# First feed-forward block: regrouping of the output-projection pieces, buffers for the last piece's output weights, and the engine for the pre-mixer normalisation scaling

A Trainium2 kernel in Tile, reviewed for correctness before it was run.

## The reference

~~~python
import jax, jax.numpy as jnp
from jax import lax
import numpy as np
D_MODEL = 1024
BATCH = 1
SEQ = 512
DEPTH = 1
GRID_W = 64
CTX_LEN = 256
ATT_HEADS = 8
ATT_KV_HEADS = 2
ATT_GROUP = ATT_HEADS // ATT_KV_HEADS
ATT_HEAD_DIM = 64
ATT_WIDTH = ATT_HEADS * ATT_HEAD_DIM
ATT_KV_WIDTH = ATT_KV_HEADS * ATT_HEAD_DIM
WINDOW = 128
BLOCK = 128
ROPE_BASE = 10000.0
HG_WIDTH = D_MODEL // 2
HG_EXPAND = 128
HG_HEADS = HG_WIDTH // HG_EXPAND
CHUNK = 64
D_FF = 2816
N_MOD = 9
IN_WIDTH = ATT_WIDTH + 2 * ATT_KV_WIDTH + 5 * HG_WIDTH + 2 * D_MODEL
EPS = 1e-6
NEG_INF = -1e30
kernel_name = 'hybrid_dit_gqa_hgrn2_macaron'
def rmsnorm(x, g):
    x32 = x.astype(jnp.float32)
    y = x32 * lax.rsqrt(jnp.mean(x32 * x32, axis=-1, keepdims=True) + EPS)
    return (y * g.astype(jnp.float32)).astype(x.dtype)
def swiglu(h, w_in, w_out):
    gate, up = jnp.split(h @ w_in, 2, axis=-1)
    return (jax.nn.silu(gate) * up) @ w_out
def ada_pre(z, g, shift, scale):
    return rmsnorm(z, g) * (1 + scale) + shift
def ada_post(z, y, g, gate, w):
    return z + w * gate * rmsnorm(y, g)
def rope_1d(x, pos):
    half = x.shape[-1] // 2
    freqs = ROPE_BASE ** (-jnp.arange(half, dtype=jnp.float32) / half)
    ang = pos.astype(jnp.float32)[:, None] * freqs[None, :]
    cos, sin = jnp.cos(ang).astype(x.dtype), jnp.sin(ang).astype(x.dtype)
    x1, x2 = x[..., :half], x[..., half:]
    return jnp.concatenate([x1 * cos - x2 * sin, x1 * sin + x2 * cos], axis=-1)
def rope_2d(x, row, col):
    h = x.shape[-1] // 2
    return jnp.concatenate([rope_1d(x[..., :h], row), rope_1d(x[..., h:], col)], axis=-1)
def split_in(p):
    sizes = (ATT_WIDTH, ATT_KV_WIDTH, ATT_KV_WIDTH, HG_WIDTH, HG_WIDTH, HG_WIDTH, HG_WIDTH, HG_WIDTH, D_MODEL, D_MODEL)
    points = [int(v) for v in np.cumsum(sizes)[:-1]]
    return jnp.split(p, points, axis=-1)
def q_heads(z):
    B, T, _ = z.shape
    return z.reshape(B, T, ATT_KV_HEADS, ATT_GROUP, ATT_HEAD_DIM).transpose(0, 2, 3, 1, 4)
def kv_heads(z):
    B, T, _ = z.shape
    return z.reshape(B, T, ATT_KV_HEADS, ATT_HEAD_DIM).transpose(0, 2, 1, 3)
def hg_heads(z):
    B, T, _ = z.shape
    return z.reshape(B, T, HG_HEADS, HG_EXPAND).transpose(0, 2, 1, 3)
def hg_merge(o):
    B, H, T, d = o.shape
    return o.transpose(0, 2, 1, 3).reshape(B, T, H * d)
def softmax_with_sink(logits, sink):
    sink_col = jnp.broadcast_to(sink, logits.shape[:-1] + (1,))
    p = jax.nn.softmax(jnp.concatenate([logits, sink_col], axis=-1), axis=-1)
    return p[..., :-1]
def window_attention(q, k, v, kc, vc, sink):
    B, KVH, G, T, hd = q.shape
    nb = T // BLOCK
    scale = hd ** -0.5
    qb = q.reshape(B, KVH, G, nb, BLOCK, hd)
    def band(z):
        zp = jnp.pad(z, ((0, 0), (0, 0), (BLOCK, BLOCK), (0, 0))).reshape(B, KVH, nb + 2, BLOCK, hd)
        return jnp.concatenate([zp[:, :, :nb], zp[:, :, 1:nb + 1], zp[:, :, 2:]], axis=3)
    kb, vb = band(k), band(v)
    blk = jnp.arange(nb)[:, None, None] * BLOCK
    qpos = blk + jnp.arange(BLOCK)[None, :, None]
    kpos = blk - BLOCK + jnp.arange(3 * BLOCK)[None, None, :]
    valid = (jnp.abs(kpos - qpos) <= WINDOW) & (kpos >= 0) & (kpos < T)
    s_band = jnp.einsum('bkgnqd,bknsd->bkgnqs', qb, kb).astype(jnp.float32) * scale
    s_band = jnp.where(valid, s_band, NEG_INF)
    s_ctx = jnp.einsum('bkgnqd,bksd->bkgnqs', qb, kc).astype(jnp.float32) * scale
    sink_b = sink.astype(jnp.float32).reshape(KVH, G)[None, :, :, None, None, None]
    p = softmax_with_sink(jnp.concatenate([s_band, s_ctx], axis=-1), sink_b).astype(v.dtype)
    o = (jnp.einsum('bkgnqs,bknsd->bkgnqd', p[..., :3 * BLOCK], vb)
         + jnp.einsum('bkgnqs,bksd->bkgnqd', p[..., 3 * BLOCK:], vc))
    return o.reshape(B, KVH, G, T, hd).transpose(0, 3, 1, 2, 4).reshape(B, T, KVH * G * hd)
def context_attention(qc, kc, vc, sink):
    B, KVH, G, L, hd = qc.shape
    s = jnp.einsum('bkgqd,bksd->bkgqs', qc, kc).astype(jnp.float32) * (hd ** -0.5)
    sink_b = sink.astype(jnp.float32).reshape(KVH, G)[None, :, :, None, None]
    p = softmax_with_sink(s, sink_b).astype(vc.dtype)
    o = jnp.einsum('bkgqs,bksd->bkgqd', p, vc)
    return o.transpose(0, 3, 1, 2, 4).reshape(B, L, KVH * G * hd)
def gated_scan(q, k, v, logf, s0):
    B, H, T, dk = q.shape
    dv = v.shape[-1]
    n = T // CHUNK
    def chunks(z):
        return jnp.moveaxis(z.reshape(B, H, n, CHUNK, z.shape[-1]), 2, 0)
    tril = jnp.tril(jnp.ones((CHUNK, CHUNK), dtype=bool))
    def step(S, inp):
        qc, kc, vc, lf = inp
        b = jnp.cumsum(lf, axis=-2)
        o_inter = jnp.einsum('bhtd,bhde->bhte', qc * jnp.exp(b), S)
        diff = b[:, :, :, None, :] - b[:, :, None, :, :]
        decay = jnp.where(tril[:, :, None], jnp.exp(jnp.minimum(diff, 0.0)), 0.0)
        scores = jnp.einsum('bhtsd,bhsd->bhts', qc[:, :, :, None, :] * decay, kc)
        o_intra = jnp.einsum('bhts,bhse->bhte', scores, vc)
        b_last = b[:, :, -1:, :]
        k_dec = kc * jnp.exp(b_last - b)
        S_new = jnp.exp(b_last[:, :, 0, :])[..., None] * S + jnp.einsum('bhsd,bhse->bhde', k_dec, vc)
        return S_new, o_inter + o_intra
    S_fin, o = lax.scan(step, s0, (chunks(q), chunks(k), chunks(v), chunks(logf)))
    return jnp.moveaxis(o, 0, 2).reshape(B, H, T, dv), S_fin
def hgrn_bidir(q, v, lf_f, k_f, lf_b, k_b, s0_f, s0_b):
    flip = lambda z: jnp.flip(z, axis=2)
    o_f, s_f = gated_scan(q, k_f, v, lf_f, s0_f)
    o_b, s_b = gated_scan(flip(q), flip(k_b), flip(v), flip(lf_b), s0_b)
    return o_f + flip(o_b), s_f, s_b
def hg_forget(z, lb):
    f = lb + (1.0 - lb) * jax.nn.sigmoid(z.astype(jnp.float32))
    return hg_heads(jnp.log(f)), hg_heads(1.0 - f)
def mixer(h, hc, w_in, sink, lb_f, lb_b, g_hnorm, w_o_attn, w_o_hgrn, w_out, need_ctx):
    B, T, _ = h.shape
    rows = T // GRID_W
    row = jnp.repeat(jnp.arange(rows, dtype=jnp.int32), GRID_W)
    col = jnp.tile(jnp.arange(GRID_W, dtype=jnp.int32), rows)
    f32 = jnp.float32
    aq, ak, av, hq, hff, hfb, hi, hg, ga, gh = split_in(h @ w_in)
    aqc, akc, avc, hqc, hffc, hfbc, hic, hgc, gac, ghc = split_in(hc @ w_in)
    q = rope_2d(q_heads(aq), row, col)
    k = rope_2d(kv_heads(ak), row, col)
    kc, vc = kv_heads(akc), kv_heads(avc)
    o_att = window_attention(q, k, kv_heads(av), kc, vc, sink)
    qhc = hg_heads(jax.nn.silu(hqc.astype(f32)))
    vhc = hg_heads(hic.astype(f32))
    lfc_f, kc_f = hg_forget(hffc, lb_f)
    lfc_b, kc_b = hg_forget(hfbc, lb_b)
    s0 = jnp.zeros((B, HG_HEADS, HG_EXPAND, HG_EXPAND), f32)
    o_hc, s_f, s_b = hgrn_bidir(qhc, vhc, lfc_f, kc_f, lfc_b, kc_b, s0, s0)
    qh = hg_heads(jax.nn.silu(hq.astype(f32)))
    vh = hg_heads(hi.astype(f32))
    lf_f, k_f = hg_forget(hff, lb_f)
    lf_b, k_b = hg_forget(hfb, lb_b)
    o_h, _, _ = hgrn_bidir(qh, vh, lf_f, k_f, lf_b, k_b, s_f, s_b)
    def readout(o, gate):
        return rmsnorm(hg_merge(o), g_hnorm).astype(gate.dtype) * jax.nn.silu(gate)
    def merge(o_a, o_r, g_a, g_r):
        return (jax.nn.sigmoid(g_a) * (o_a @ w_o_attn) + jax.nn.sigmoid(g_r) * (o_r @ w_o_hgrn)) @ w_out
    y = merge(o_att, readout(o_h, hg), ga, gh)
    if not need_ctx:
        return y, None
    o_attc = context_attention(q_heads(aqc), kc, vc, sink)
    yc = merge(o_attc, readout(o_hc, hgc), gac, ghc)
    return y, yc
def setup_inputs(seed: int = 0) -> dict:
    key = jax.random.key(seed)
    ks = jax.random.split(key, 20)
    f32 = jnp.float32
    def nrm(k, shape, scale):
        return jax.random.normal(k, shape, f32) * scale
    D = D_MODEL
    return {
        'x': nrm(ks[0], (BATCH, SEQ, D), 1.0),
        'c': nrm(ks[1], (BATCH, D), 1.0),
        'ctx': nrm(ks[2], (BATCH, CTX_LEN, D), 1.0),
        'c_ctx': nrm(ks[3], (D,), 1.0),
        'w_ada': nrm(ks[4], (DEPTH, D, N_MOD * D), 0.5 * D ** -0.5),
        'b_ada': nrm(ks[5], (DEPTH, N_MOD * D), 0.02),
        'norm_pre': 1.0 + nrm(ks[6], (DEPTH, 3, D), 0.02),
        'norm_post': 1.0 + nrm(ks[7], (DEPTH, 3, D), 0.02),
        'ffn1_w_in': nrm(ks[8], (DEPTH, D, 2 * D_FF), D ** -0.5),
        'ffn1_w_out': nrm(ks[9], (DEPTH, D_FF, D), D_FF ** -0.5),
        'ffn2_w_in': nrm(ks[10], (DEPTH, D, 2 * D_FF), D ** -0.5),
        'ffn2_w_out': nrm(ks[11], (DEPTH, D_FF, D), D_FF ** -0.5),
        'mix_w_in': nrm(ks[12], (DEPTH, D, IN_WIDTH), D ** -0.5),
        'attn_sink': nrm(ks[13], (DEPTH, ATT_HEADS), 0.5),
        'hgrn_lb_fwd': nrm(ks[14], (DEPTH + 1, HG_WIDTH), 0.5),
        'hgrn_lb_bwd': nrm(ks[15], (DEPTH + 1, HG_WIDTH), 0.5),
        'hgrn_norm': 1.0 + nrm(ks[16], (DEPTH, HG_WIDTH), 0.02),
        'w_o_attn': nrm(ks[17], (DEPTH, ATT_WIDTH, D), ATT_WIDTH ** -0.5),
        'w_o_hgrn': nrm(ks[18], (DEPTH, HG_WIDTH, D), HG_WIDTH ** -0.5),
        'w_out': nrm(ks[19], (DEPTH, D, D), D ** -0.5),
    }
def reference(x, c, ctx, c_ctx, w_ada, b_ada, norm_pre, norm_post, ffn1_w_in, ffn1_w_out,
              ffn2_w_in, ffn2_w_out, mix_w_in, attn_sink, hgrn_lb_fwd, hgrn_lb_bwd, hgrn_norm,
              w_o_attn, w_o_hgrn, w_out):
    B, T, D = x.shape
    lb_f_all = jnp.cumsum(jax.nn.softmax(hgrn_lb_fwd.astype(jnp.float32), axis=0), axis=0)
    lb_b_all = jnp.cumsum(jax.nn.softmax(hgrn_lb_bwd.astype(jnp.float32), axis=0), axis=0)
    xc = ctx
    for l in range(DEPTH):
        need_ctx = l < DEPTH - 1
        mod = (jax.nn.silu(c) @ w_ada[l] + b_ada[l]).reshape(B, N_MOD, 1, D)
        mod_c = (jax.nn.silu(c_ctx) @ w_ada[l] + b_ada[l]).reshape(N_MOD, D)
        m = [mod[:, j] for j in range(N_MOD)]
        mc = [mod_c[j] for j in range(N_MOD)]
        h = ada_pre(x, norm_pre[l, 0], m[0], m[1])
        x = ada_post(x, swiglu(h, ffn1_w_in[l], ffn1_w_out[l]), norm_post[l, 0], m[2], 0.5)
        hc = ada_pre(xc, norm_pre[l, 0], mc[0], mc[1])
        xc = ada_post(xc, swiglu(hc, ffn1_w_in[l], ffn1_w_out[l]), norm_post[l, 0], mc[2], 0.5)
        h = ada_pre(x, norm_pre[l, 1], m[3], m[4])
        hc = ada_pre(xc, norm_pre[l, 1], mc[3], mc[4])
        y, yc = mixer(h, hc, mix_w_in[l], attn_sink[l], lb_f_all[l], lb_b_all[l], hgrn_norm[l],
                      w_o_attn[l], w_o_hgrn[l], w_out[l], need_ctx)
        x = ada_post(x, y, norm_post[l, 1], m[5], 1.0)
        h = ada_pre(x, norm_pre[l, 2], m[6], m[7])
        x = ada_post(x, swiglu(h, ffn2_w_in[l], ffn2_w_out[l]), norm_post[l, 2], m[8], 0.5)
        if need_ctx:
            xc = ada_post(xc, yc, norm_post[l, 1], mc[5], 1.0)
            hc = ada_pre(xc, norm_pre[l, 2], mc[6], mc[7])
            xc = ada_post(xc, swiglu(hc, ffn2_w_in[l], ffn2_w_out[l]), norm_post[l, 2], mc[8], 0.5)
    return x
_drawn_inputs = setup_inputs
def setup_inputs(seed=0):
    import zlib
    import numpy as np
    out = dict(_drawn_inputs(seed))
    spreads = {}
    factors = {'norm_pre': 5.931,
     'norm_post': 7.179,
     'attn_sink': 8.0,
     'hgrn_lb_fwd': 7.203,
     'hgrn_lb_bwd': 7.337,
     'hgrn_norm': 8.0}
    for name, (base, spread) in spreads.items():
        noise = np.random.default_rng([zlib.crc32(name.encode()), seed]).standard_normal(out[name].shape)
        drawn = base * np.exp(spread * noise) if base else spread * noise
        out[name] = __import__('jax').numpy.asarray(drawn.astype(out[name].dtype))
    for name, factor in factors.items():
        out[name] = (out[name] * factor).astype(out[name].dtype)
    return out
~~~

## The kernel before

This version passed the check below.

Parts that the change does not touch are left out, as marked.

~~~python
from contextlib import ExitStack
import numpy as np
import concourse.bass as bass
import concourse.tile as tile
from concourse import mybir
from concourse.ap import AP
from concourse._compat import with_exitstack
F32 = mybir.dt.float32
F32R = mybir.dt.float32r
AF = mybir.ActivationFunctionType
ALU = mybir.AluOpType
AX = mybir.AxisListType
P = 128
D = 1024
KD = D // P
T = 512
L = 256
TA = T + L
NX = T // P
NT = TA // P
FF = 2816
NF = FF // P
EPS = 1e-6
HG = 512
NH = 4
HW_LEVELS = (1, 2, 4, 8, 16)
C_AQ, C_AK, C_AV, C_HQ, C_HF, C_HB, C_HI, C_HG, C_GA, C_GH = (
    0, 512, 640, 768, 1280, 1792, 2304, 2816, 3328, 4352)
R_B, R_PRE, R_LBF, R_LBB, R_C, R_CC = 0, 72, 96, 104, 112, 120
# ... lines 30 to 32 left out
def kernel_body(ctx: ExitStack, tc: tile.TileContext, i, out):
    nc = tc.nc
    core = ctx.enter_context(tc.tile_pool(name="core", bufs=1))
    psum = ctx.enter_context(tc.tile_pool(name="psum", bufs=1, space=bass.MemoryType.PSUM))
# ... lines 37 to 40 left out
    def ps(tag="mm", shape=(P, 512)):
        return psum.tile(list(shape), F32, tag=tag, name=nm(tag), bufs=4)
    def ct(shape, tag, dt=F32, bufs=1, pool=None):
        return (pool or core).tile(list(shape), dt, tag=tag, name=nm(tag), bufs=bufs)
    def f32(ap):
        return ap.bitcast(F32)
    def split(hi, lo, src):
        nc.scalar.copy(hi, src)
        nc.vector.tensor_tensor(out=lo, in0=src, in1=f32(hi), op=ALU.subtract)
    def mm3(outs, sh, sl, start, stop):
        for o, mh, ml in outs:
# ... lines 52 to 55 left out
    def steps(work, n):
        while n and work:
            try:
                next(work[0])
# ... lines 60 to 73 left out
    def split_w(raw):
        hi = ct([P, KD, P], "wh", F32R, bufs=3)
        lo = ct([P, KD, P], "wl", F32R, bufs=3)
        split(hi, lo, raw)
        return hi, lo
    f1x = ctx.enter_context(ExitStack())
    ax = f1x.enter_context(tc.tile_pool(name="ax", bufs=1, reuse_waits="tile"))
    start = ctx.enter_context(ExitStack())
    st = start.enter_context(tc.tile_pool(name="st", bufs=1, reuse_waits="tile"))
# ... lines 83 to 94 left out
    ORDER = (4, 5, 0, 1, 2, 3)
    tok = [None] * NT
    for t in range(NT):
        tok[t] = ct([P, D], "tok", bufs=6)
    def load_tok(t):
        src = i["x"][0, t * P:(t + 1) * P, :] if t < NX else i["ctx"][0, (t - NX) * P:(t - NX + 1) * P, :]
        nc.sync.dma_start(tok[t], src)
    mcol = {}
    vec = ct([P, P], "vec")
    def make_cols(n, v, shift, scale):
        a = ct([P, KD], f"colA{n}{v}")
        b = ct([P, KD], f"colB{n}{v}")
        jb, js = 3 * n, 3 * n + 1
        nc.vector.tensor_tensor(out=b, in0=shift, in1=vec[:, R_B + jb * KD:R_B + (jb + 1) * KD], op=ALU.add)
        nc.vector.tensor_tensor(out=a, in0=scale, in1=vec[:, R_B + js * KD:R_B + (js + 1) * KD], op=ALU.add)
        nc.vector.scalar_tensor_tensor(out=a, in0=a, scalar=1.0, in1=vec[:, R_PRE + n * KD:R_PRE + (n + 1) * KD],
                                       op0=ALU.add, op1=ALU.mult)
        mcol[n, v] = lambda k: (a[:, k:k + 1], b[:, k:k + 1])
    KH = KD // 2
    NQ = 4
    KQ = KD // NQ
# ... lines 116 to 118 left out
    def start_mods(qt):
# ... lines 120 to 122 left out
        for k in range(0, KD, 2):
            if qt and (4 * qt + k // 2) % 10 >= 4:
                w = ct([P, 2, 2 * nc0], "tok", bufs=6)
            else:
                w = ct([P, 2, 2 * nc0], "wa0", bufs=4, pool=st)
# ... lines 128 to 135 left out
            yield
            eng = nc.gpsimd if qt and k in (0, 4) else nc.vector
            eng.tensor_tensor(out=wl, in0=w, in1=f32(wh), op=ALU.subtract)
            for m in (wh, wl):
                for u in range(2):
                    nc.tensor.matmul(acc[:4, :], lhsT=csx[:, k + u, :], rhs=m[:, u, :], start=k + u == 0 and m is wh,
                                     stop=k + u == KD - 1 and m is wl)
            yield
        row = ct([4, 512], "row", pool=st)
# ... lines 145 to 159 left out
    def load_rows():
# ... lines 161 to 168 left out
        nc.vector.tensor_copy(bias0[:, 0, :], vec[:, R_B:R_B + KD])
        nc.vector.tensor_scalar(bias0[:, 1, :], vec[:, R_B + KD:R_B + 2 * KD], 1.0, None, ALU.add)
    def rstd(z, n, scratch):
        ss = ct([P, 1], "ss", bufs=8)
        if isinstance(z, (list, tuple)):
# ... lines 174 to 182 left out
        return r
    def pre_xn(t, xn):
        r = rstd(tok[t], D, xn)
        nc.vector.tensor_scalar(xn, tok[t], r, None, ALU.mult)
        return xn
    def make_hT(n, hh, hl, toks, xns, pool, tags):
# ... lines 189 to 193 left out
            segs.append((0, nx, 0))
        if nx < w:
            segs.append((nx, w, 1))
        for k in range(KD):
            pt = ps("aux")
            for q, xn in enumerate(xns):
                nc.tensor.transpose(pt[:, q * P:(q + 1) * P], xn[:, k * P:(k + 1) * P], ident)
            h32 = ct([P, w], tags[k % 2], pool=pool)
            for a, b, v in segs:
                ca, cb = mcol[n, v](k)
                if k == 0:
                    nc.vector.tensor_scalar(h32[:, a:b], pt[:, a:b], ca, cb, ALU.mult, ALU.add)
                else:
                    nc.scalar.activation(h32[:, a:b], pt[:, a:b], AF.Identity, bias=cb, scale=ca)
            hi = hh[:, k, c0:c0 + w]
            nc.vector.tensor_copy(hi, h32[:, :w])
            nc.vector.tensor_tensor(out=hl[:, k, c0:c0 + w], in0=h32[:, :w], in1=f32(hi), op=ALU.subtract)
            yield
    def proj_all(ws, hT, groups, by_k=False):
        hh, hl = hT
        if by_k:
            outs = [[ps() for _ in groups] for _ in ws]
            for k in range(KD):
                for n, (wh, wl) in enumerate(ws):
                    mm3([(o[:, :b - a], hh[:, k, a:b], hl[:, k, a:b]) for o, (a, b) in zip(outs[n], groups)],
                        wh[:, k, :], wl[:, k, :], k == 0, k == KD - 1)
            return [[o[:, :b - a] for o, (a, b) in zip(out, groups)] for out in outs]
        outs = [ps() for _ in ws]
        for a, b in groups:
            for o, (wh, wl) in zip(outs, ws):
                for k in range(KD):
                    mm3([(o[:, a:b], hh[:, k, a:b], hl[:, k, a:b])], wh[:, k, :], wl[:, k, :], k == 0, k == KD - 1)
        return [[o] for o in outs]
    def proj(w, hT, groups, outs=None):
        wh, wl = w
        hh, hl = hT
        outs = outs or [ps() for _ in groups]
        for k in range(KD):
            mm3([(o[:, :b - a], hh[:, k, a:b], hl[:, k, a:b]) for o, (a, b) in zip(outs, groups)],
                wh[:, k, :], wl[:, k, :], k == 0, k == KD - 1)
        return [o[:, :b - a] for o, (a, b) in zip(outs, groups)]
    background = []
    credit = [0.0]
    def tick(n):
        credit[0] = credit[0] + n if background else 0.0
        while background and credit[0] > 0:
            try:
                credit[0] -= next(background[0])
            except StopIteration:
                background.pop(0)
    def run_pieces(in_tile, w_out, ntok, pool, pieces, yacc, last, final_pre, order, w4, wo_bufs):
        order = order or range(ntok)
        def out_w(j):
            raw = ct([P, D], "w4", bufs=4, pool=w4) if w4 else ct([P, D], "wraw", bufs=3)
            nc.sync.dma_start(raw, w_out[j * P:(j + 1) * P, :])
            if j == NF - 1:
                hi, lo = ct([P, D], "wh", F32R, bufs=3), ct([P, D], "wl", F32R, bufs=3)
            else:
                hi = ct([P, D], "woh", F32R, bufs=wo_bufs, pool=pool)
                lo = ct([P, D], "wol", F32R, bufs=wo_bufs, pool=pool)
            split(hi, lo, raw)
            return hi, lo
        def out_phase(acts, ws, first, final):
            for t in order:
                o = [ps() for _ in range(2)]
                for hs in ((0,), (1,)) if final and t == order[-1] else ((0, 1),):
                    for q, ((ah, al), (wh, wl)) in enumerate(zip(acts, ws)):
                        mm3([(o[h], wh[:, h * 512:(h + 1) * 512], wl[:, h * 512:(h + 1) * 512]) for h in hs],
                            ah[:, t * P:(t + 1) * P], al[:, t * P:(t + 1) * P], q == 0, q == len(ws) - 1)
                if final:
                    last(t, o)
                    continue
                for h in range(2):
                    y = yacc[t][:, h * 512:(h + 1) * 512]
                    if first:
                        nc.scalar.copy(y, o[h])
                    else:
                        nc.vector.tensor_tensor(out=y, in0=y, in1=o[h], op=ALU.add)
        prev = None
        j = 0
        for n, size in enumerate(pieces):
            acts = []
            for q in range(size):
                acts.append(in_tile(j + q))
                if q == 0 and prev:
                    out_phase(*prev)
            ws = [out_w(j + q) for q in range(size)]
            prev = (acts, ws, n == 0, n == len(pieces) - 1)
            j += size
        tick(1000)
        if final_pre:
            final_pre()
        out_phase(*prev)
    F_U1, F_U2, F_T3, F_B11, F_B21, F_T4, F_B22 = range(7)
    H4 = KD // 2
    class Forms:
        def __init__(self, nt, nat, ext):
            self.nt, self.nat, self.ext = nt, nat, ext
        def at(self, f, k, n=1):
            if f <= F_T3:
                return [e[f][:, k:k + n, :] for e in self.ext]
            f -= F_B11
            return [h[:, f % 2 * H4 + k:f % 2 * H4 + k + n, f // 2 * self.nt:(f // 2 + 1) * self.nt] for h in self.nat]
        def sums(self, r11, r12, r21, r22, t4):
            self.t4 = t4
            k = 0
            for b11, b12, b21, b22, z in zip(r11, r12, r21, r22, t4):
                n = b11.shape[1]
                nc.vector.tensor_tensor(out=b11, in0=b11, in1=b12, op=ALU.subtract)
                nc.vector.tensor_tensor(out=b12, in0=b22, in1=b12, op=ALU.subtract)
                nc.vector.scalar_tensor_tensor(out=b22, in0=b11, scalar=-1.0, in1=b22, op0=ALU.mult, op1=ALU.subtract)
# ... lines 305 to 315 left out
    def ffn7(w_in, w_out, B, ntok, pool, w4, pieces, yacc, last, pre, sums, acts, by_k=False, nstd=2, ticks=0,
             wo_bufs=3, final_pre=None, order=None):
        nt = B.nt
        def weights(j):
            U = load_w(w_in[:, FF + j * P:FF + (j + 1) * P])
            G = load_w(w_in[:, j * P:(j + 1) * P])
# ... lines 322 to 333 left out
        def product(o, w, k0, f, first=False):
            wh, wl = w
            for k in range(H4):
                wk = wh[:, k0 + k, :]
                mh, ml = (m[:, 0, :] for m in B.at(f, k))
                nc.tensor.matmul(o, lhsT=wk, rhs=mh, start=first and k == 0, stop=False, skip_group_check=True)
                nc.tensor.matmul(o, lhsT=wk, rhs=ml, start=False, stop=False, skip_group_check=True)
                nc.tensor.matmul(o, lhsT=wl[:, k0 + k, :], rhs=mh, start=False, stop=k == H4 - 1,
# ... lines 342 to 388 left out
        def in_tile(j):
# ... lines 390 to 403 left out
            C = ps("aux")[:, :nt]
# ... lines 405 to 412 left out
            nc.vector.tensor_tensor(out=up[:, 1, :], in0=up[:, 1, :], in1=C, op=ALU.add)
            nc.scalar.activation(sg[:, 1, :], sg[:, 1, :], AF.Silu, scale=-1.0)
            product(A, g1, H4, F_T4)
            nc.scalar.activation(sg[:, 0, :], A, AF.Silu, scale=-1.0)
            nc.vector.tensor_tensor(out=up, in0=sg, in1=up, op=ALU.mult)
            return put_act(up)
        run_pieces(in_tile, w_out, ntok, pool, pieces, yacc, last, final_pre, order, w4, wo_bufs)
    W = i["mix_w_in"][0]
    def wcols(c):
        return split_w(load_w(W[:, c:c + P]))
    def tok_w(c, spare=False):
        ws = []
        for q in range(2):
            raw = ct([P, 4, 256], "wraw", bufs=3)
            nc.sync.dma_start(raw, W[q * 512:(q + 1) * 512, c:c + 256].rearrange("(k p) f -> p k f", p=P))
            if spare and q:
                hi, lo = (ct([P, 4, 256], "gg", F32R, bufs=3) for _ in range(2))
            else:
                hi = ct([P, 4, 256], "wh", F32R, bufs=3)
                lo = ct([P, 4, 256], "wl", F32R, bufs=3)
            split(hi, lo, raw)
            ws.append((hi, lo))
        return ws
    def v_w(blk, spare=False):
        return tok_w(C_HI + blk * 256, spare)
    def proj_tok(ws, hT, toks, take):
        for t in toks:
            o = ps()
            for k in range(KD):
                hi, lo = ws[k // 4]
                mm3([(o[:, :256], hi[:, k % 4, :], lo[:, k % 4, :])],
                    hT[0][:, k, t * P:(t + 1) * P], hT[1][:, k, t * P:(t + 1) * P], k == 0, k == KD - 1)
            take(t, o[:, :256])
# ... lines 446 to 448 left out
    def start_hT(k):
        h = xT[k // KH][:, k % KH, :]
        (ca, cb), (cca, ccb) = mcol[0, 0](k), mcol[0, 1](k)
        nc.scalar.activation(h[:, :T], h[:, :T], AF.Identity, bias=cb, scale=ca)
        nc.vector.tensor_scalar(h[:, T:], h[:, T:], cca, ccb, ALU.mult, ALU.add)
        nc.vector.tensor_copy(hh[:, k, :], h)
        nc.vector.tensor_tensor(out=hl[:, k, :], in0=h, in1=f32(hh[:, k, :]), op=ALU.subtract)
    def start_tok(t):
        load_tok(t)
        yield
        r = rstd(tok[t], D, ct([P, D], "junk", mybir.dt.bfloat16, bufs=2, pool=st))
        yield
        nc.vector.tensor_scalar(tok[t], tok[t], r, None, ALU.mult)
        yield
        pts = [ps("aux") for _ in range(2)]
        for k in range(KD):
            nc.tensor.transpose(pts[k // KH][:, k % KH * P:(k % KH + 1) * P], tok[t][:, k * P:(k + 1) * P], ident)
        yield
        for h, copy in enumerate((nc.scalar.copy, nc.vector.tensor_copy)):
            copy(xT[h][:, :, t * P:(t + 1) * P], pts[h].rearrange("p (a b) -> p a b", b=P))
        yield
    E = mybir.EngineType
    with tc.manual_schedule(engines={E.Activation, E.DVE, E.Pool, E.PE}):
        mods = [start_mods(q) for q in range(NQ)]
        now = None
        for n, t in enumerate(ORDER):
            prev, now = now, start_tok(t)
            if n < 4:
                next(mods[0])
            if n == 0:
                load_rows()
            next(now)
            if n < 4:
                next(mods[0])
            if prev:
                next(prev)
            next(now)
            if n < 4:
                next(mods[0])
            if prev:
                next(prev)
            next(now)
            if n == 4:
                raw1 = [load_w(i["ffn1_w_in"][0][:, u * FF:u * FF + P]) for u in range(2)]
                next(mods[0])
                next(mods[0])
        pre1 = [split_w(raw1[0])]
        next(now)
        next(now)
    for q in range(NQ):
        if q < NQ - 1:
            for _ in mods[q + 1]:
                pass
        for k in range(KQ):
            start_hT(q * KQ + k)
            if q == k == 0:
                pre1.append(split_w(raw1[1]))
    pre1.append(split_w(load_w(i["ffn1_w_in"][0][:, P:2 * P])))
    start.close()
    GROUPS = ((0, T), (T, TA))
    HT_STEPS = {5: 8, 1: 8}
    PIECES1 = (1, 2, 2, 2, 2, 2, 2, 2, 2, 2, 3)
    PIECES = (1, 3, 3, 3, 3, 3, 2, 4)
    gg = {}
    with tc.tile_pool(name="f1", bufs=1, reuse_waits="tile") as f1:
        MW = 256
        def mod_tile(kind, pool, dt=F32):
            if isinstance(pool, dict):
                pool = pool[kind]
                if isinstance(pool, list):
                    pool.append(pool.pop(0))
                    return pool[-1]
            return ct([P, MW], kind, dt, bufs=2, pool=pool)
        def mod_part(j, h, vs, pool):
            accs = [mod_tile("macc", pool) for _ in vs]
            for k in range(KD):
                w = mod_tile("wa", pool)
                nc.sync.dma_start(w, i["w_ada"][0, k * P:(k + 1) * P, j * D + h * MW:j * D + (h + 1) * MW])
                for v, a in zip(vs, accs):
                    if k == 0:
                        nc.vector.tensor_scalar(a, w, cs[:, v, k:k + 1], None, ALU.mult)
                    else:
                        nc.vector.scalar_tensor_tensor(out=a, in0=w, scalar=cs[:, v, k:k + 1], in1=a,
                                                       op0=ALU.mult, op1=ALU.add)
                yield len(vs)
            outs = []
            for v, a in zip(vs, accs):
                o = ps("aux")[:, :MW]
                hi, lo = (mod_tile("mx", pool, F32R) for _ in range(2))
                split(hi, lo, a)
                yield 1
                nc.tensor.matmul(o, lhsT=ones, rhs=hi, start=True, stop=False)
                nc.tensor.matmul(o, lhsT=ones, rhs=lo, start=False, stop=True)
                outs.append(o)
            return outs
        def mod_cols(n, vs, pool):
            cols = {(j, v): ct([P, KD], "mc", bufs=4) for j in range(2) for v in vs}
            nb = MW // P
            for j in range(2):
                for h in range(D // MW):
                    outs = yield from mod_part(3 * n + j, h, vs, pool)
                    for v, o in zip(vs, outs):
                        m = mod_tile("mx", pool)
                        nc.vector.tensor_tensor(out=m.rearrange("p (a b) -> p a b", b=P),
                                                in0=o.rearrange("p (a b) -> p a b", b=P),
                                                in1=view(ident, 0, [(0, nb), (1, P)]), op=ALU.mult)
                        nc.vector.tensor_reduce(out=cols[j, v][:, h * nb:(h + 1) * nb],
                                                in_=m.rearrange("p (a b) -> p a b", b=P), axis=AX.X, op=ALU.add)
            for v in vs:
                make_cols(n, v, cols[0, v], cols[1, v])
        def mod_gate(n, vs, w, pool):
            j = 3 * n + 2
            for v in vs:
                gg[n, v] = ct([P, D], "gg", bufs=3)
            for h in range(D // MW):
                cols = slice(h * MW, (h + 1) * MW)
                outs = yield from mod_part(j, h, vs, pool)
                bb = mod_tile("mx", pool)
                b_, np_ = i["b_ada"], i["norm_post"]
                nc.sync.dma_start(bb, AP(b_.tensor, b_.offset + j * D + h * MW, [[0, P], [1, MW]]))
                gb = mod_tile("mx", pool)
                nc.sync.dma_start(gb, AP(np_.tensor, np_.offset + n * D + h * MW, [[0, P], [1, MW]]))
                for v, o in zip(vs, outs):
                    g = gg[n, v][:, cols]
                    nc.vector.tensor_tensor(out=g, in0=o, in1=bb, op=ALU.add)
                    nc.vector.scalar_tensor_tensor(out=g, in0=g, scalar=float(w), in1=gb, op0=ALU.mult, op1=ALU.mult)
        N1 = TA // 2
        ext = [ct([P, 3, H4, N1], tag, F32R, pool=f1) for tag in ("fxh", "fxl")]
        forms1 = Forms(N1, (hh, hl), [[e[:, f] for f in range(3)] for e in ext])
        act1 = []
        def sums1():
            t4 = [ct([P, 2, N1], "tok", bufs=6) for _ in range(2)]
            blocks = [[x[:, k:k + 2, h * N1:(h + 1) * N1] for k in (0, 2)] for x in xT for h in range(2)]
            forms1.sums(*blocks, t4)
            act1.extend(ct([P, 4, TA], "act", F32R, bufs=2, pool=ax) for _ in range(2))
        def sums1_t4():
            forms1.last()
            for t in ORDER:
                tok[t] = ct([P, D], "tok", bufs=6)
        slot = [0]
        def acts1():
            n = slot[0] % 4
            slot[0] += 1
            return [a[:, n, :] for a in act1]
        h2 = []
        waiting = {}
        hts = []
        scrs = []
        def post(t, o, n, v, w4, res):
            y = tok[t]
            if not scrs:
                x4 = ct([P, 4, D], "fxh", pool=w4)
                scrs.extend(x4[:, n, :] for n in range(4))
            scr = scrs[t % 4]
            for h in range(2):
                hc = slice(h * 512, (h + 1) * 512)
                nc.vector.tensor_tensor(out=y[:, hc], in0=y[:, hc], in1=o[h], op=ALU.add)
            r = rstd(y, D, ct([P, D], "up", mybir.dt.bfloat16, bufs=2, pool=w4))
            nc.vector.tensor_tensor(out=scr, in0=y, in1=gg[n, v], op=ALU.mult)
            nc.vector.scalar_tensor_tensor(out=y, in0=scr, scalar=r, in1=res, op0=ALU.mult, op1=ALU.add)
            return scr
        def last1(t, o):
            res = ct([P, D], "wraw", bufs=3)
            src = i["x"][0, t * P:(t + 1) * P, :] if t < NX else i["ctx"][0, (t - NX) * P:(t - NX + 1) * P, :]
            nc.sync.dma_start(res, src)
            scr = post(t, o, 0, 0 if t < NX else 1, f1, res)
            waiting[t] = pre_xn(t, scr)
            for s in sets:
                if t == s[-1]:
                    if not h2:
                        h2.extend(ct([P, KD, TA], tag, F32R) for tag in ("hh", "hl"))
                    hts.append(make_hT(1, *h2, s, [waiting[q] for q in s], f1, tags=("wch", "wcl")))
            steps(hts, HT_STEPS.get(t, 0))
        background += [mod_gate(0, (0, 1), 0.5, f1), mod_cols(1, (0, 1), f1)]
        first_w = []
        def final_pre():
            first_w.append(v_w(0))
        ffn7(i["ffn1_w_in"][0], i["ffn1_w_out"][0], forms1, NT, f1, None, PIECES1, tok, last1, pre=pre1,
             sums=(sums1, sums1_t4), acts=acts1, by_k=True, ticks=1.7, wo_bufs=2, final_pre=final_pre, order=ORDER)
        steps(hts, 1000)
        hh2, hl2 = h2
    f1x.close()
    hT = (hh2, hl2)
    mixp = ctx.enter_context(ExitStack())
    rctx = ExitStack()
    mx = rctx.enter_context(tc.tile_pool(name="mx", bufs=1, reuse_waits="tile", side="right"))
    rTh = ct([P, NH, T], "rTh", F32R, pool=mx)
    rTl = ct([P, NH, T], "rTl", F32R, pool=mx)
    with tc.tile_pool(name="mh", bufs=1, reuse_waits="tile") as mh:
        m6 = ct([P, 6, 32], "m6", pool=mh)
        nc.sync.dma_start(m6, i["m6"].rearrange("p (a b) -> p a b", b=32))
        hn = i["hgrn_norm"]
        gs = ct([P, NX, HG], "gs", pool=mh)
        vt = ct([P, NT, HG], "vt", pool=mh)
        lb = ct([P, 2, 4], "lb", pool=mh)
        oml = ct([P, 2, 4], "oml", pool=mh)
        for d, r in ((0, R_LBB), (1, R_LBF)):
            nc.vector.tensor_tensor(out=lb[:, d, :], in0=vec[:, r:r + 4], in1=vec[:, r + 4:r + 8], op=ALU.subtract)
        nc.scalar.activation(lb, lb, AF.Sigmoid)
        nc.vector.tensor_scalar(oml, lb, -1.0, 1.0, ALU.mult, ALU.add)
        o_tok = [ct([P, 2, HG], "tok", bufs=6) for _ in range(2)]
        def hgrn_in(n, pf=None):
            F = ct([P, 2, TA], "F", pool=mh)
            for d, c0 in ((1, C_HF), (0, C_HB)):
                outs = pf if pf and d else proj(wcols(c0 + n * P), hT, GROUPS)
                for o, (a, b) in zip(outs, GROUPS):
                    nc.scalar.activation(F[:, d, a:b], o, AF.Sigmoid)
            oq, = proj(wcols(C_HQ + n * P), hT, ((0, T),))
            q = ct([P, T], "q", pool=mh)
            nc.scalar.activation(q, oq, AF.Sigmoid)
            nc.vector.tensor_tensor(out=q, in0=q, in1=oq, op=ALU.mult)
            return F, q
        def hgrn_head(n, F, q):
            K = ct([P, 2, TA], "K", pool=mh)
            for d in range(2):
                nc.vector.tensor_scalar(F[:, d, :], F[:, d, :], oml[:, d, n:n + 1], lb[:, d, n:n + 1], ALU.mult, ALU.add)
                nc.vector.tensor_scalar(K[:, 1 - d, :], F[:, d, :], -1.0, 1.0, ALU.mult, ALU.add)
            Q = ct([P, 2, T], "Q", bufs=2, pool=mh)
            nc.vector.tensor_tensor(out=Q, in0=F[:, :, :T], in1=view(q, 0, [(0, 2), (1, T)]), op=ALU.mult)
            Ks = ct([P, T], "Ks", pool=mh)
            nc.vector.tensor_tensor(out=Ks, in0=K[:, 0, :T], in1=K[:, 1, :T], op=ALU.add)
            at = ps("aux")
# ... lines 671 to 714 left out
            A = ct([P, NX, P], "A", pool=mh)
# ... lines 716 to 728 left out
            KT = ct([P, 10, P], "KT", pool=mh)
# ... lines 730 to 735 left out
            U = {}
# ... lines 737 to 743 left out
            S = ct([P, 2, NX, P], "S", pool=mh)
# ... lines 745 to 800 left out
        for t in range(NX):
            o = o_tok[t // 2][:, t % 2, :]
            scr = ct([P, HG], "km", bufs=2, pool=mh)
            r = rstd(o, HG, scr)
            nc.vector.scalar_tensor_tensor(out=gs[:, t, :], in0=o, scalar=r, in1=gs[:, t, :], op0=ALU.mult, op1=ALU.mult)
        for k in range(NH):
# ... lines 807 to 811 left out
    oap = oactx.enter_context(tc.tile_pool(name="oa", bufs=1, reuse_waits="tile", side="right"))
    oah = ct([P, 4, T], "oah", F32R, pool=oap)
    oal = ct([P, 4, T], "oal", F32R, pool=oap)
    def gate(n, u, s, func=AF.Sigmoid, outs=None):
        o, = proj(wcols((C_GA, C_GH)[u] + n * P), hT, ((0, T),), outs)
        nc.scalar.activation(s[:, u * T:(u + 1) * T], o, func)
    sigs = {}
    early_gates = []
    def early_gate():
        n, u = divmod(len(early_gates), 2)
        if u == 0:
            sigs[n] = ct([P, 2 * T], "gg", bufs=3)
        gate(n, u, sigs[n], AF.Copy, gate_o)
        early_gates.append((n, u))
    with tc.tile_pool(name="ma", bufs=1, reuse_waits="tile") as ma:
        trig = ct([P, 2, T], "tok", bufs=6)
        cos, sin = trig[:, 0, :], trig[:, 1, :]
        nc.sync.dma_start(cos, i["cos"])
# ... lines 830 to 835 left out
        nsk = ct([P, 8], "nsk", pool=ma)
        nc.vector.tensor_scalar(nsk, sk, -1.0, None, ALU.mult)
        swap = [(u + 16) % 32 for u in range(32)]
        def rope(o):
# ... lines 840 to 847 left out
        H = (slice(0, 64), slice(64, P))
        spare = ct([P, D], "tok", F32R, bufs=6)
        kk = [spare[:, :TA], ct([P, TA], "kk", F32R, pool=ma)]
        kl = [ct([P, TA], f"kl{kv}", F32R, pool=ma) for kv in range(2)]
        KG = ((0, T), (T, TA))
# ... lines 853 to 873 left out
        def q_pair(g):
            raws = raw_q[g // 2]
            hi = ct([P, KD, P], "wh", F32R, bufs=3)
            lo = ct([P, KD, P], "wl", F32R, bufs=3)
            for u, raw in enumerate(raws):
                src = raw[:, :, (g % 2) * 64:(g % 2) * 64 + 64]
                split(hi[:, :, u * 64:(u + 1) * 64], lo[:, :, u * 64:(u + 1) * 64], src)
            oq, = proj((hi, lo), hT, ((0, T),))
            z = rope(oq)
            qq = []
# ... lines 884 to 889 left out
        def head_scores(g, kv, qq):
# ... lines 891 to 895 left out
            for b in range(NX):
# ... lines 897 to 906 left out
                l0 = (w0 - b + 1) * P
                nc.vector.tensor_tensor_reduce(out=s[:, :nw], in0=sw[:, :nw], in1=lr[:, l0:l0 + nw], scale=-0.125,
                                               scalar=nsk[:, h:h + 1], op0=ALU.add, op1=ALU.min, accum_out=nms[:, b, 0:1])
                nc.vector.tensor_scalar(s[:, nw:nw + L], sc[:, :L], -0.125, nms[:, b, 0:1], ALU.mult, ALU.min,
                                        accum_out=nms[:, b, 1:2])
                nc.scalar.activation(s[:, :nw + L], s[:, :nw + L], AF.Exp, bias=nms[:, b, 1:2], scale=-1.0,
                                     accum_out=sums[:, b:b + 1])
                probs.append(s)
# ... lines 915 to 918 left out
            for b in range(NX):
                nw = (min(b + 2, NX) - max(b - 1, 0)) * P
                if b == 0:
                    nc.scalar.activation(probs[b][:, :nw + L], probs[b][:, :nw + L], AF.Copy, scale=es[:, b:b + 1])
                else:
                    nc.vector.tensor_scalar(probs[b][:, :nw + L], probs[b][:, :nw + L], es[:, b:b + 1], None, ALU.mult)
            return probs
        def head_out(g, kv, probs):
# ... lines 927 to 953 left out
        load_q(1)
        prev = None
        gate_o = [ps()]
        for g in range(4):
# ... lines 958 to 967 left out
    bx = ctx.enter_context(tc.tile_pool(name="bx", bufs=1, reuse_waits="tile"))
    b7 = [ct([P, 4, MW], tag, pool=bx) for tag in ("b7h", "b7l")]
    with tc.tile_pool(name="mg", bufs=1, reuse_waits="tile") as mg:
        merged = {}
        mpool = {"macc": [b7[0][:, n] for n in (0, 1)], "wa": [b7[1][:, n] for n in range(4)], "mx": mg}
        def merge(n, sa, sh):
# ... lines 974 to 988 left out
            hi = ct([P, T], "mgh", F32R, bufs=8, pool=mg)
            lo = ct([P, T], "mgl", F32R, bufs=8, pool=mg)
            split(hi, lo, sa)
            merged[n] = (hi, lo)
        for n in range(KD):
            if n == 2:
                background.extend([mod_gate(1, (0,), 1.0, mpool), mod_cols(2, (0,), mpool)])
            if n not in sigs:
                sigs[n] = ct([P, 2 * T], "w4", bufs=4, pool=bx)
            for u in range(2):
                if (n, u) in early_gates:
# ... lines 1000 to 1011 left out
        with tc.tile_pool(name="yw", bufs=1, reuse_waits="tile", side="right") as yw:
            w2 = i["ffn2_w_in"][0]
            wout = []
            for k in range(KD):
                raw = ct([P, D], "wraw", bufs=3)
                nc.sync.dma_start(raw, i["w_out"][0, k * P:(k + 1) * P, :])
                hi, lo = ct([P, D], "woh", F32R, bufs=4, pool=yw), ct([P, D], "wol", F32R, bufs=4, pool=yw)
                split(hi, lo, raw)
                wout.append((hi, lo))
            pre2 = [split_w(load_w(w2[:, 0:P])), split_w(load_w(w2[:, FF:FF + P])),
                    split_w(load_w(w2[:, P:2 * P]))]
# ... lines 1023 to 1027 left out
            B = {f: ct([P, H4, N2], "w4", bufs=4, pool=bx) for f in (F_B11, F_B21, F_T4, F_B22)}
            def hT_forms(half, xns):
                for f, k0 in ((F_B11, 0), (F_B21, H4)) if half == 0 else ((F_T4, 0), (F_B22, H4)):
                    for k in range(H4):
# ... lines 1032 to 1034 left out
                        ca, cb = mcol[2, 0](k0 + k)
                        nc.scalar.activation(B[f][:, k, :], pt[:, :N2], AF.Identity, bias=cb, scale=ca)
                        if k % 2:
                            split(*forms2.at(f, k - 1, 2), B[f][:, k - 1:k + 1, :])
# ... lines 1039 to 1048 left out
            for t in range(NX):
                for k in range(KD - 4, KD):
                    y_step(t, k)
                z = ct([P, D], "tok", bufs=6)
                r = rstd(po[t], D, ct([P, D], "junk", mybir.dt.bfloat16, pool=mg))
                for h in range(2):
                    hc = slice(h * 512, (h + 1) * 512)
                    nc.vector.tensor_tensor(out=z[:, hc], in0=po[t][h], in1=gg[1, 0][:, hc], op=ALU.mult)
                nc.vector.scalar_tensor_tensor(out=tok[t], in0=z, scalar=r, in1=tok[t], op0=ALU.mult, op1=ALU.add)
                xns.append(pre_xn(t, ct([P, D], "xn", bufs=2, pool=mg) if t < 2 else z))
                if t % 2:
                    hT_forms(t // 2, xns[-2:])
    mixp.close()
    with tc.tile_pool(name="f2", bufs=1, reuse_waits="tile") as f2:
# ... lines 1063 to 1068 left out
        def acts2():
            return [ct([P, T], tag, F32R, bufs=4, pool=f2) for tag in ("acth", "actl")]
        yacc = [ct([P, D], "tok", bufs=6) for _ in range(2)] + [ct([P, D], "yacc", bufs=2, pool=f2) for _ in range(2)]
        def last2(t, o):
            y = yacc[t]
            s2 = ct([P, 2], "ss2", bufs=4)
            yg = ct([P, D], "w4", bufs=4, pool=bx)
            junk = ct([P, 512], "junk", pool=f2)
            hs = [slice(h * 512, (h + 1) * 512) for h in range(2)]
# ... lines 1078 to 1086 left out
            for hc in hs:
                nc.vector.scalar_tensor_tensor(out=y[:, hc], in0=yg[:, hc], scalar=r, in1=tok[t][:, hc],
                                               op0=ALU.mult, op1=ALU.add)
                nc.sync.dma_start(out[0, t * P:(t + 1) * P, hc], y[:, hc])
        ffn7(i["ffn2_w_in"][0], i["ffn2_w_out"][0], forms2, NX, f2, bx, PIECES, yacc, last2,
             pre=pre2, sums=(sums2, sums2_t4), acts=acts2, ticks=0.5)
_INS = ["x", "c", "ctx", "c_ctx", "w_ada", "b_ada", "norm_pre", "norm_post", "ffn1_w_in", "ffn1_w_out",
        "ffn2_w_in", "ffn2_w_out", "mix_w_in", "attn_sink", "hgrn_lb_fwd", "hgrn_lb_bwd", "hgrn_norm",
        "w_o_attn", "w_o_hgrn", "w_out"]
def shape_constants():
# ... lines 1097 to 1100 left out
    pos = np.stack([t // 64, t % 64]).astype(f)
    ang = pos[:, None, :] * freqs[None, :, None]
    cos = np.repeat(np.cos(ang)[:, None], 2, axis=1).reshape(64, T)
    sin = np.stack([-np.sin(ang), np.sin(ang)], axis=1).reshape(64, T)
    a, b = np.arange(32)[:, None], np.arange(32)[None, :]
    m6 = [a == b] + [(a // (2 * h) == b // (2 * h)) & (a // h != b // h) for h in HW_LEVELS]
    m6 = np.stack(m6, axis=1).astype(f).reshape(32, 192)
    qi, kj = np.arange(P)[:, None], np.arange(P)[None, :]
    lr = np.concatenate([kj >= qi, kj < P + 0 * qi, kj <= qi], axis=1)
    return {"ident": np.eye(P, dtype=f), "cos": np.tile(cos, (2, 1)).astype(f), "sin": np.tile(sin, (2, 1)).astype(f),
            "m6": np.tile(m6, (4, 1)), "lr": np.where(lr, f(0), f(-8e30)).astype(f)}
def kernel(**inputs):
# ... lines 1113 to 1117 left out
    args = {n: nc.dram_tensor(n, a.shape, mybir.dt.from_np(a.dtype), kind="ExternalInput").ap()
            for n, a in arrays.items()}
    out = nc.dram_tensor("y", (1, T, D), F32, kind="ExternalOutput").ap()
# ... lines 1121 to 1125 left out
~~~

## The change

The 22 hidden tiles of the first feed-forward block are grouped as nine pairs and a final four instead of a single, nine pairs and a final three. This saves one pass that evacuates PSUM and adds into the token accumulators. The extra weight pair held by the final piece goes into the `fxl` slot, which is free once the last input tile has used the transformed activations. The row scaling before the mixer's transposes moves from VectorE to ScalarE to balance the load in the tail.

~~~diff
--- before.py
+++ after.py
@@ -245,9 +245,12 @@
         order = order or range(ntok)
         def out_w(j):
             raw = ct([P, D], "w4", bufs=4, pool=w4) if w4 else ct([P, D], "wraw", bufs=3)
             nc.sync.dma_start(raw, w_out[j * P:(j + 1) * P, :])
-            if j == NF - 1:
+            if w4 is None and j == NF - 2:
+                x4 = ct([P, 4, D], "fxl", F32R, pool=pool)
+                hi, lo = x4[:, 0, :], x4[:, 1, :]
+            elif j == NF - 1:
                 hi, lo = ct([P, D], "wh", F32R, bufs=3), ct([P, D], "wl", F32R, bufs=3)
             else:
                 hi = ct([P, D], "woh", F32R, bufs=wo_bufs, pool=pool)
                 lo = ct([P, D], "wol", F32R, bufs=wo_bufs, pool=pool)
@@ -506,9 +509,9 @@
     pre1.append(split_w(load_w(i["ffn1_w_in"][0][:, P:2 * P])))
     start.close()
     GROUPS = ((0, T), (T, TA))
     HT_STEPS = {5: 8, 1: 8}
-    PIECES1 = (1, 2, 2, 2, 2, 2, 2, 2, 2, 2, 3)
+    PIECES1 = (2, 2, 2, 2, 2, 2, 2, 2, 2, 4)
     PIECES = (1, 3, 3, 3, 3, 3, 2, 4)
     gg = {}
     with tc.tile_pool(name="f1", bufs=1, reuse_waits="tile") as f1:
         MW = 256
@@ -611,9 +614,11 @@
             res = ct([P, D], "wraw", bufs=3)
             src = i["x"][0, t * P:(t + 1) * P, :] if t < NX else i["ctx"][0, (t - NX) * P:(t - NX + 1) * P, :]
             nc.sync.dma_start(res, src)
             scr = post(t, o, 0, 0 if t < NX else 1, f1, res)
-            waiting[t] = pre_xn(t, scr)
+            r = rstd(tok[t], D, scr)
+            nc.scalar.activation(scr, tok[t], AF.Copy, scale=r)
+            waiting[t] = scr
             for s in sets:
                 if t == s[-1]:
                     if not h2:
                         h2.extend(ct([P, KD, TA], tag, F32R) for tag in ("hh", "hl"))
~~~

## The check

The check is the build for the chip, then a run in the instruction-level simulator with its race detector on. The run must end, and the outputs must be finite and agree with the reference within bounds. The ways it can end:

A. it passes
B. a data race: two accesses to the same memory (SBUF, PSUM or DRAM) that nothing orders, a PSUM bank conflict among them
C. a semaphore race: a wait that different increments can meet, or an increment or clear that is not ordered with a wait and can change what the wait sees
D. deadlock or hang: instructions wait on each other for ever, whether the build finds the cycle, the simulator stops, or the run times out
E. NaN or inf turns up in an output or on the way
F. wrong values: finite, but they differ from the reference by more than the check allows
G. a read of memory that was never written or still holds another tile's data, or an access out of bounds
H. the build refuses the kernel: no space, an operand or instruction that the hardware rules do not allow, or a check of the builder such as low-precision accumulation
I. the chip stops the program with an error

## The review, before the run

**Piece arithmetic.** `PIECES1` sums to 9·2 + 4 = 22 = `NF`, so every `j` is visited once. `n == 0` still marks the first write of `yacc`, and the last index still marks the final phase.

**Activation slots (highest risk).** `acts1` hands out slot `slot[0] % 4`, so tile j uses slot j % 4.
- In the final piece, tiles 18, 19, 20, 21 take slots 2, 3, 0, 1. All four are live until the final `out_phase`.
- Slots 0 and 1 were last used by tiles 16 and 17. Their `out_phase(*prev)` is issued at `q == 0`, right after `in_tile(18)` and before `in_tile(20)` overwrites slot 0.
- Slots 2 and 3 held 14 and 15, which were consumed right after `in_tile(16)`.
- The pairs before this follow the same pattern, with at most three live. Four slots suffice exactly, and Tile tracks the write-after-read.

**First piece.** The order is now `in_tile(0)`, `in_tile(1)`, `out_w(0)`, `out_w(1)`, `in_tile(2)`, `out_phase`. The accumulators are rebound in `sums1_t4` (`tok[t] = ct([P, D], "tok", bufs=6)`). The earlier version already needed that before an `out_phase` placed after `in_tile(1)`. The first write of `yacc` is now one tile later, so the rebinding still precedes it. The two `t4` tiles in `tok` are consumed by `forms1.last()` before the rebinding.

**Output weights.** `woh`/`wol` have `wo_bufs=2`.
- A pair fills both slots. The next pair's `out_w` comes after the `out_phase` that frees them.
- In the final piece 18 and 19 take these two, 20 takes `fxl`, and 21 takes one `wh`/`wl`.
- `v_w(0)` takes the other two `wh`/`wl`, so 1 + 2 = 3 matches `bufs=3`, as before.

**The `fxl` slot.** The old tenant is `[P, 3, H4, N1]`, 4608 words (18432 bytes). The new one is `[P, 4, D]`, 4096 words (16384 bytes), so the slot does not grow.
- The old tenant's last readers are the products of `in_tile(21)`. `ws = [out_w(j + q) ...]` runs only after all four input tiles are issued, so no program-order cycle exists. The slot's release orders the overwrite.
- Only rows 0 and 1 are written and only those are read.
- `fxh` is already reused this way in `post`, with a change of shape and dtype.
- `x4[:, 0, :]` is F32R, so `split` and `f32(hi)` see the same kinds of operand as `hh[:, k, :]`.
- The second block passes `bx` as `w4`, so `w4 is None` excludes it.

**`wraw` ring.** `raw` for tile 20 may sit until `in_tile(21)` drains, holding one of three slots. Everything it waits on is earlier in the code, so it only delays later loads.

**PSUM.** `out_phase` still takes two `mm` banks per token tile. Each bank's chain now spans four weight pairs, with start at `q == 0` and stop at `q == 3`. No new bank is shared.

**ScalarE scaling.** `rstd(tok[t], D, scr)` is the call inside `pre_xn` with the same scratch, then `scr` is overwritten with `tok[t] * r`.
- `AF.Copy` with a `[P, 1]` scale is already used on `probs`.
- The Trainium skill's page "ScalarE: Activation LUTs" gives fp32 internal compute and per-partition pointer operands for scale, and puts copy in every table set. Precision and table state are therefore sound.
- `scr` index `t % 4` in order 4, 5, 0, 1, 2, 3 reuses 0 and 1 at tokens 0 and 1. `HT_STEPS[5] = 8` issues all eight transpose steps for the preceding set first, as before.

**Numerics.** Only the summation grouping changes. The hi/lo split is the same.

**Background work.** Nothing visible ties `tick` to piece boundaries, and `tick(1000)` still finishes `gg` and `mcol[1]` before `last1`.

**Least trusted place.** The `fxl` reuse deserves the least trust, since a hidden late reader of the transformed activations would break it. The `fxh` precedent and the position after `in_tile(21)` close it. A smaller doubt is a bare tile as `scale=r`, but `r` is already passed bare as a scalar operand elsewhere.

Chances: A 91%, B 1%, C 0.5%, D 2.5%, E 0.5%, F 1.5%, G 1%, H 1.5%, I 0.5%.

Forecast: A.

## The result

The version passed the check. It also gave the right result on a Trainium2 chip.

## Which parts matter

Each of these was run through the same check:

- the change without its part at lines 249 to 249 (from `if j == NF - 1:`) of the kernel before: deadlocked ("DeadlockException: Deadlock detected! / Tile woh_865_4921 (needed by I-4923, InstTensorCopy from kernel.py::48) is waiting for a slot of tag 'woh' of pool 'f1' (bufs=2); all of that tag's slots are held by woh_859_4909, woh_862_4915. / Tile wraw_913_5116 (needed by I-5117, InstDMACopy from kernel.py::613) is waiting for a slot of tag 'wraw' of pool 'core' (bufs=3); all of that tag's slots are held by wraw_864_4919, wraw_878_4969, wraw_887_5014.")
- the change without its part at lines 510 to 510 (from `PIECES1 = (1, 2, 2, 2, 2, 2, 2, 2, 2, 2, 3)`) of the kernel before: passed the check
- the change without its part at lines 615 to 615 (from `waiting[t] = pre_xn(t, scr)`) of the kernel before: passed the check

## Why

**Output weights of the last piece.** This is the place where a run decides. `PIECES1` ends in 4, so the last piece covers tiles 18, 19, 20 and 21. Their four weight pairs must all be live in the final `out_phase`, because in code order each token's chain runs over all of them before the next token starts. `woh` and `wol` have `wo_bufs=2` and hold 18 and 19. Tile 21 takes `wh`/`wl`. Tile 20 takes rows 0 and 1 of the `fxl` tile under `if w4 is None and j == NF - 2:`.

With that branch left out, the build reported a deadlock. The waiter is `woh_865_4921`, and the holders are `woh_859_4909` and `woh_862_4915`. One `out_w` call makes three tiles (raw, hi, lo), so numbers three apart fit consecutive calls. Earlier pieces have at most two tiles, so the first call that can find both slots held for good is the one for tile 20, behind 18 and 19.

In code order, both holders and then the waiter come in the `ws = [...]` list. The reads that would release the holders come after it, in `out_phase(*prev)`. The first token's chain reads pair `q == 2` before the second token reads pair `q == 0` again. Each token takes two of the four `mm` slots, so the third token's chain can start only when an earlier token's chain, with its read of pair `q == 2`, has ended. The waiter's copy therefore waits for reads that follow a read of its own data.

The second line of that message names the DMA at `kernel.py::613`. That is the load of `res` in `last1`, two lines above `waiting[t] = pre_xn(t, scr)`. One of its holders, `wraw_864_4919`, is the raw tile numbered just before `woh_865`, whose split could not run. That wait is a consequence of the first one.

With `PIECES1` put back and the branch kept, the check passed. Tile 20 then simply has a buffer of its own in a piece of three.

**The `fxl` slot itself.** Its earlier tenant is the low half of `ext`, read through `B.at(f, k)` for `f <= F_T3`. All input tiles of the piece are issued before `ws = [out_w(j + q) for q in range(size)]`, so no later input tile reads it. The slot's release orders the overwrite. The new tile has 4·1024 = 4096 words and the old one 3·4·384 = 4608, so the slot does not grow. Had `out_w(20)` been issued before `in_tile(21)`, its write would have waited on readers that come later in the code (not run).

**Activation slots.** `n = slot[0] % 4` gives tiles 18 to 21 the slots 2, 3, 0 and 1. `out_phase(*prev)` at `q == 0` reads slots 0 and 1 for tiles 16 and 17, before tiles 20 and 21 write them. These are slices, chosen by index, of two tiles (one high, one low), so no pool slot limits how many are live. A piece of five would first run out of `woh` slots; given weight buffers for it, it would overwrite the slot of its own first tile before its output phase reads it, and the result would be wrong values (not run).

**First piece.** With a pair first, the first `out_phase` moves from after `in_tile(1)` to after `in_tile(2)`. The accumulators are still rebound before it, since the older, earlier position already worked.

**Scaling on ScalarE.** The row factor is computed by the same `rstd(tok[t], D, scr)` call as inside `pre_xn`. The product is still one fp32 multiply by a per-partition value. With `pre_xn` put back the check passed too, so the other two parts do not need this one.

**Not settled.** No run isolates the activation slots or the `fxl` release, and part of `in_tile` is not visible. Whether the regrouping or the engine move saves time is not shown by any run.

## On a chip

Correctness on a chip is not left open here, because the same version also gave the right result on a Trainium2 chip. A simulator pass alone may not show whether the ScalarE copy finds its function in the active table set; the Trainium skill's page "ScalarE: Activation LUTs" says that a missing function writes wrong results without a fault and that copy is in every set. The speed of the regrouping on the chip rests on nothing shown.

## The review in hindsight

The forecast was right. The deciding step was the count of weight pairs: "In the final piece 18 and 19 take these two, 20 takes `fxl`, and 21 takes one `wh`/`wl`." The run without the `fxl` branch confirms that this is what the change stands on. The review did not say that the larger last piece deadlocks without that branch.

The step "`ws = [out_w(j + q) ...]` runs only after all four input tiles are issued" closed the other side, by placing the overwrite after the last reader that the visible code shows.

One argument was thinner than the rest. A bare `r` as ScalarE's `scale` was accepted because VectorE takes it bare, while the visible ScalarE precedent on `probs` uses a slice. The run closed it.

## What to carry to other kernels

When a group of accumulated products grows, count every operand that must stay live until the last chain that reads it ends, and compare the count with the buffers of its tag. One pool tile too many deadlocked the build in the run without the extra buffer. Slices of one tile chosen by index have no such stop, so count them by hand as well. When a dead tile's slot supplies the extra buffer, check that the new tile's first write comes after the old tile's last reader in code order and that the size fits.
